# A change to a kernel

A Trainium2 kernel in raw Bass. Each change is traced through the code before it is run; then its result is given, and at the end why.

## The inputs

From the reference program:

~~~python
D_MODEL = 1024
BATCH = 1
SEQ = 2048
DEPTH = 1
DEC_BATCH = 8
DEC_SEQ = 1
PAST_LEN = 2048
PAGE_SIZE = 128
HEAD_DIM = 64
N_HEADS = 8
D_ATT = N_HEADS * HEAD_DIM
D_CONV = D_MODEL - D_ATT
D_MIX = D_ATT + D_CONV
DILATED_CFGS = ((128, 1), (512, 4), (2048, 16))
WIN_MAX = max(w for w, _ in DILATED_CFGS)
ATT_BLK = 128
CONV_W = 31
NUM_BUCKETS = 32
MAX_DISTANCE = WIN_MAX
N_GROUPS = 4
EXPERTS_PER_GROUP = 8
N_EXPERTS = N_GROUPS * EXPERTS_PER_GROUP
TOP_K = 2
D_EXPERT = 512
EXPERT_BLK = 128
EPS = 1e-6
NEG_INF = -1e30
D_IN = 3 * D_ATT + 2 * D_CONV
kernel_name = 'hybrid_dilated_attn_conformer_conv_hmoe_step'
_drawn_inputs = setup_inputs
def setup_inputs(seed: int = 0) -> dict:
    key = jax.random.key(seed)
    ks = jax.random.split(key, 26)
    nrm = lambda k, s, sc: jax.random.normal(k, s, jnp.float32) * sc
    D = D_MODEL
    return {
        'x_prompt': nrm(ks[0], (BATCH, SEQ, D), 1.0),
        'x_sample': nrm(ks[1], (DEC_BATCH, DEC_SEQ, D), 1.0),
        'cache_k': nrm(ks[2], (DEPTH, DEC_BATCH, WIN_MAX, N_HEADS, HEAD_DIM), 1.0),
        'cache_v': nrm(ks[3], (DEPTH, DEC_BATCH, WIN_MAX, N_HEADS, HEAD_DIM), 1.0),
        'state_conv': nrm(ks[4], (DEPTH, DEC_BATCH, CONV_W - 1, D_CONV), 0.5),
        'c_prompt': nrm(ks[5], (BATCH, D), 1.0),
        'c_sample': nrm(ks[6], (DEC_BATCH, D), 1.0),
        'rel_bias': nrm(ks[7], (NUM_BUCKETS, N_HEADS), 0.1),
        'w_ada': nrm(ks[8], (DEPTH, D, 6 * D), 0.5 * D ** -0.5),
        'b_ada': nrm(ks[9], (DEPTH, 6 * D), 0.01),
        'g_norm1': 1.0 + nrm(ks[10], (DEPTH, D), 0.01),
        'w_in': nrm(ks[11], (DEPTH, D, D_IN), D ** -0.5),
        'conv_w': nrm(ks[12], (DEPTH, CONV_W, D_CONV), CONV_W ** -0.5),
        'conv_b': nrm(ks[13], (DEPTH, D_CONV), 0.01),
        'ln_g': 1.0 + nrm(ks[14], (DEPTH, D_CONV), 0.01),
        'ln_b': nrm(ks[15], (DEPTH, D_CONV), 0.01),
        'w_out': nrm(ks[16], (DEPTH, D_MIX, D), D_MIX ** -0.5),
        'g_norm2': 1.0 + nrm(ks[17], (DEPTH, D), 0.01),
        'w_router_group': nrm(ks[18], (DEPTH, D, N_GROUPS), D ** -0.5),
        'b_router_group': nrm(ks[19], (DEPTH, N_GROUPS), 0.01),
        'w_router_expert': nrm(ks[20], (DEPTH, D, N_EXPERTS), D ** -0.5),
        'b_router_expert': nrm(ks[21], (DEPTH, N_EXPERTS), 0.01),
        'w_expert_gate': nrm(ks[22], (DEPTH, N_EXPERTS, D, D_EXPERT), D ** -0.5),
        'w_expert_up': nrm(ks[23], (DEPTH, N_EXPERTS, D, D_EXPERT), D ** -0.5),
        'w_expert_down': nrm(ks[24], (DEPTH, N_EXPERTS, D_EXPERT, D), D_EXPERT ** -0.5),
        'g_final': 1.0 + nrm(ks[25], (D,), 0.01),
    }
def setup_inputs(seed=0):
    import zlib
    import numpy as np
    out = dict(_drawn_inputs(seed))
    spreads = {}
    factors = {'rel_bias': 8.0,
     'b_ada': 3.798,
     'g_norm1': 5.799,
     'conv_b': 8.0,
     'ln_g': 8.0,
     'ln_b': 8.0,
     'g_norm2': 7.69,
     'b_router_group': 8.0,
     'b_router_expert': 15.304,
     'g_final': 32.063}
    for name, (base, spread) in spreads.items():
        noise = np.random.default_rng([zlib.crc32(name.encode()), seed]).standard_normal(out[name].shape)
        drawn = base * np.exp(spread * noise) if base else spread * noise
        out[name] = jnp.asarray(drawn.astype(out[name].dtype))
    for name, factor in factors.items():
        out[name] = (out[name] * factor).astype(out[name].dtype)
    return out
~~~

## The kernel

This version passes the check below. Parts that the changes do not touch are left out, as marked.

~~~python
from contextlib import ExitStack
import math
import numpy as np
import concourse.bass as bass
import concourse.mybir as mybir
from concourse.alu_op_type import AluOpType as ALU
F32 = mybir.dt.float32
F32R = mybir.dt.float32r
I32 = mybir.dt.int32
U32 = mybir.dt.uint32
ACT = mybir.ActivationFunctionType
AX = mybir.AxisListType
ds = bass.ds
P = 128
SEQ = 2048
DEC = 8
D = 1024
KD = D // P
HEADS = 8
DH = 64
DATT = HEADS * DH
DCONV = D - DATT
KC = DCONV // P
DIN = 3 * DATT + 2 * DCONV
TAPS = 31
# ... lines 26 to 28 left out
BUCKETS = 32
GROUPS = 4
PER = 8
NEXP = GROUPS * PER
DEXP = 512
KF = DEXP // P
# ... lines 35 to 38 left out
ROWS = SEQ + DEC
CAP = (ROWS + P - 1) // P * P
MAXBLK = NEXP + (2 * ROWS) // P + 1
VEC = 384
NUMW = DATT + 2 * HEADS
def t5_bucket(dist):
    n = np.maximum(np.asarray(dist), 0)
    half = BUCKETS // 2
# ... lines 47 to 49 left out
def constant_columns():
# ... lines 51 to 73 left out
    parts["lower"] = np.tile((np.arange(NEXP)[None, :] < np.arange(NEXP)[:, None]).reshape(1, -1), (P, 1))
# ... lines 75 to 86 left out
    at, cols = {}, []
    n = 0
    for name, a in parts.items():
        at[name] = (n, a.shape[1])
        cols.append(np.asarray(a, np.float32))
        n += a.shape[1]
    return at, np.ascontiguousarray(np.concatenate(cols, axis=1))
def decoder_step(nc, t, const_at, stop_after=99):
    with ExitStack() as whole:
        def persistent(name, shape, dt=F32):
            return whole.enter_context(nc.sbuf_tensor(name, shape, dt))
        K = persistent("K", [P, t["constants"].shape[1]])
        def const(name, rows=P):
            n, w = const_at[name]
            return K[0:rows, n:n + w]
# ... lines 102 to 143 left out
    def sem(name):
        mine.append(nc.alloc_semaphore(name))
        return mine[-1]
# ... lines 147 to 151 left out
def setup_and_modulation(nc, t, dr, const, K, state, WIN_SB):
    NCH = 6 * D // 512
    with ExitStack() as ctx:
        def sb(name, shape, dt=F32):
            return ctx.enter_context(nc.sbuf_tensor(name, shape, dt))
        def ps(name, shape):
            return ctx.enter_context(nc.psum_tensor(name, shape, F32))
        sem = stage_semaphores(nc, ctx)
        CN = sb("CN", [P, D])
# ... lines 161 to 167 left out
        VE = sb("VE", [HEADS, 3 * VEC])
        Z = sb("Z", [P, NEXP * CAP // P], I32)
        TP = ps("TP0", [P, KD, P])
        MP = ps("MP0", [P, 2, 512])
        BP = ps("BP0", [P, 4, 512])
# ... lines 173 to 181 left out
        with nc.Block() as block:
# ... lines 183 to 228 left out
            def _(dve):
# ... lines 230 to 234 left out
                for b in range(3):
                    last = nc.vector.tensor_copy(VE[:, b * VEC:(b + 1) * VEC], BP[0:HEADS, b, 0:VEC])
# ... lines 237 to 244 left out
            def _(pe):
                pe.wait_ge(consts_in, 16)
                pe.wait_ge(silu_ready, 1)
                for k in range(KD):
                    last = nc.tensor.transpose(TP[:, k], CN[:, k * P:(k + 1) * P], const("ident"))
# ... lines 250 to 265 left out
def input_projection(nc, t, dr, const, WIN_SB):
    with ExitStack() as ctx:
        def sb(name, shape, dt=F32):
            return ctx.enter_context(nc.sbuf_tensor(name, shape, dt))
        def ps(name, shape):
            return ctx.enter_context(nc.psum_tensor(name, shape, F32))
        sem = stage_semaphores(nc, ctx)
# ... lines 273 to 277 left out
        CW, TAPW = sb("CW", [TAPS + 1, DCONV]), sb("TAPW", [P, KC, TAPS + 1])
        GEXT = sb("GEXT", [P, KC, TAPS - 1 + P])
        CONV = sb("CONV", [P, KC, P])
        TP = ps("TP1", [P, KD, P])
        PJ = ps("PJ", [P, 5, 512])
        GT = ps("GT", [P, KC, P])
        mods_in, gain_ready, taps_in = sem("mods_in"), sem("gain_ready"), sem("taps_in")
        taps_psum, taps_ready, ext_zero = sem("taps_psum"), sem("taps_ready"), sem("ext_zero")
        x_in, ssq_ready, ms_ready, rstd_ready = sem("x_in"), sem("ssq_ready"), sem("ms_ready"), sem("rstd_ready")
# ... lines 287 to 297 left out
        with nc.Block() as block:
            @block.sync
            def _(sp):
                for n, which in enumerate((1, 0)):
                    dst = (GAIN, SHIFT)[n]
# ... lines 303 to 436 left out
            def _(pe):
                pe.wait_ge(taps_in, 32)
                for c in range(KC):
                    last = nc.tensor.transpose(GT[:, c, 0:TAPS + 1], CW[:, c * P:(c + 1) * P], const("ident")[0:TAPS + 1, 0:TAPS + 1])
# ... lines 441 to 446 left out
                        mm = nc.tensor.transpose(TP[:, k], H[:, k * P:(k + 1) * P], const("ident"))
# ... lines 448 to 458 left out
                        mm = nc.tensor.transpose(GT[:, c], GLU[:, c * P:(c + 1) * P], const("ident"))
# ... lines 460 to 474 left out
def prompt_attention(nc, t, dr, const):
# ... lines 476 to 486 left out
    HH = HEADS // 2
    branch = [s[1] for s in segments for _ in range(s[2])]
    width = [s[0] for s in segments for _ in range(s[2])]
    shape = [(branch[g], width[g - 1] if g else 0, width[g], width[g + 1] if g + 1 < BLOCKS else 0) for g in range(BLOCKS)]
# ... lines 491 to 505 left out
    with ExitStack() as ctx:
        def sb(name, shape, dt=F32):
            return ctx.enter_context(nc.sbuf_tensor(name, shape, dt))
        def ps(name, shape):
            return ctx.enter_context(nc.psum_tensor(name, shape, F32))
        sem = stage_semaphores(nc, ctx)
# ... lines 512 to 532 left out
        with nc.Block() as block:
            @block.sync
            def _(sp):
# ... lines 536 to 539 left out
                def load(g, seg, j):
                    nk, b, _, r, n = seg
                    n1 = n(j)
                    own, first = (n1 * P, (n1 - nk + 1) * P) if isinstance(n1, int) else (sp.snap(n1 * P), sp.snap((n1 - nk + 1) * P))
# ... lines 544 to 563 left out
            def _(pool):
# ... lines 565 to 575 left out
                def store(g, seg, j):
                    nk, b, _, r, n = seg
                    n1 = n(j)
                    first = pool.snap(n1 * P) if not isinstance(n1, int) else n1 * P
# ... lines 580 to 587 left out
                for n, seg in enumerate(segments):
                    last = seg[2] - 1 if n == len(segments) - 1 else seg[2]
# ... lines 590 to 635 left out
            def _(act):
                def take_probs(g, nk):
                    for u in range(2):
                        act.wait_ge(p_turned, g * 4 + (u + 1) * 2 // nk)
                        nc.scalar.copy(PTS[:, u], TB[u][:]).then_inc(first_pt, 1)
# ... lines 641 to 653 left out
                def take_rows(g):
                    act.wait_ge(pv_done, g + 1)
                    wait(act, o_out, g * 16)
                    nc.scalar.copy(O[:], OP[:]).then_inc(o_taken, 1)
# ... lines 658 to 667 left out
            def _(pe):
# ... lines 669 to 671 left out
                        mm = nc.tensor.transpose(TQ[:, h], QN[:, h * P:(h + 1) * P], const("ident"))
                    mm.then_inc(q_turned, 1)
                def turn_k(g, nk, u):
                    if u == 0:
                        pe.wait_ge(k_in, g * 16 + 16)
                    for n in range(4):
                        pair, k = u * HH // nk + n // nk, n % nk
                        mm = nc.tensor.transpose(TB[u][:, n], KN[:, k, pair * P:(pair + 1) * P], const("ident"))
# ... lines 680 to 693 left out
                        mm = nc.tensor.transpose(TB[u % 2][:, n], PR[head // HH][:, head % HH, k * P:(k + 1) * P], const("ident"))
                    mm.then_inc(p_turned, 2 // nk)
                def values(g, nk, u):
# ... lines 697 to 700 left out
                    for n in range(4):
                        head, k = u * 4 // nk + n // nk, n % nk
                        cols = slice(head // 2 * P, head // 2 * P + P)
# ... lines 704 to 706 left out
                def round_(g, b, before, nk, behind):
# ... lines 708 to 716 left out
                    for n, u in enumerate(range(max(units - 2, 0), units)):
# ... lines 718 to 731 left out
def decode_mixers(nc, t, dr, const, state):
# ... lines 733 to 735 left out
    with ExitStack() as ctx:
        def sb(name, shape, dt=F32):
            return ctx.enter_context(nc.sbuf_tensor(name, shape, dt))
        def ps(name, shape):
            return ctx.enter_context(nc.psum_tensor(name, shape, F32))
        sem = stage_semaphores(nc, ctx)
        R = sb("DROWS", [DEC, 4, DATT])
# ... lines 743 to 746 left out
        P0, P8 = sb("P0", [BH, 1]), sb("P8", [DEC, HEADS])
        PTD, PB, OM = sb("PTD", [P, 3, BH]), sb("PB", [P, 3, HEADS]), sb("OM", [HEADS, DATT])
        ROW, ATT, A0 = sb("ROW", [1, DATT]), sb("ATT", [DEC, DATT]), sb("A0", [DEC, DATT])
        ST, CWR = sb("ST", [4 * TS, 2, DCONV]), sb("CWR", [4 * TS, DCONV])
# ... lines 751 to 756 stand in the diff
        step, exp_ready, p0_ready, p0_out, p8_in = sem("softmax_step"), sem("dexp_ready"), sem("p0_ready"), sem("p0_out"), sem("p8_in")
        p_turned, ptd_ready, pb_ready, od_done, om_ready, or_done, row_ready, row_out, att_in = (sem("p_turned"), sem("ptd_ready"), sem("pb_ready"), sem("od_done"),
                                                                                               sem("om_ready"), sem("or_done"), sem("row_ready"), sem("row_out"), sem("att_in"))
        row_free = sem("row_free")
        cstep, conv_sum, var_ready, rs_ready, th_ready, mix_ready, mix_out, state_out = (sem("cstep"), sem("conv_sum"), sem("var_ready"), sem("rs_ready"), sem("th_ready"),
                                                                                        sem("mix_ready"), sem("mix_out"), sem("state_out"))
        with nc.Block() as block:
            @block.sync
            def _(sp):
                sp.dma_start(R[:], dr["dec"].rearrange("n b c -> b n c")).then_inc(rows_in, 16)
                with sp.Fori(0, DEC) as b:
                    sp.wait_ge(red_done, b + 1)
                    sp.dma_start(QB[:], dr["dec"][0, ds(b, 1), :].to_broadcast([P, DATT])).then_inc(k_in, 16)
                    for n, dil in enumerate(DILATIONS):
                        keys = t["cache_k"][ds(b, 1), (WIN - P * dil) * DATT:].rearrange("a (p x) -> (a p) x", p=P)[:, 0:DATT]
                        sp.dma_start(CK[:, n], keys).then_inc(k_in, 16)
                with sp.Fori(0, DEC) as b:
                    sp.wait_ge(od_done, b + 1)
                    for n, dil in enumerate(DILATIONS):
                        vals = t["cache_v"][ds(b, 1), (WIN - P * dil) * DATT:].rearrange("a (p x) -> (a p) x", p=P)[:, 0:DATT]
# ... lines 777 to 782 stand in the diff
                    pool.dma_start(CWR[b * TS:(b + 1) * TS, :], t["conv_w"][0, 0:TS, :]).then_inc(conv_in, 16)
                pool.dma_start(ST[:], t["state_conv"].rearrange("b (w c) -> (b w) c", w=TS).rearrange("(n r) c -> r n c", n=2)).then_inc(conv_in, 16)
                for dst, src in ((WL, t["conv_w"][0, TS:TAPS, :]), (CB, t["conv_b"]), (LG, t["ln_g"]), (LB, t["ln_b"])):
                    pool.dma_start(dst[:], src.to_broadcast([DEC, DCONV])).then_inc(conv_in, 16)
# ... lines 787 to 798 left out
                with pool.Fori(0, DEC) as b:
                    pool.wait_ge(row_ready, b + 1)
                    pool.dma_start(dr["mix"][ds(b, 1), 0:DATT], ROW[:]).then_inc(row_out, 16)
                    pool.wait_ge(row_out, b * 16 + 16)
                    pool.sem_inc(row_free, 1)
                pool.wait_ge(row_out, 16 * DEC)
                pool.dma_start(ATT[:], dr["mix"][:, 0:DATT]).then_inc(att_in, 16)
                pool.wait_ge(mix_ready, 2)
                pool.dma_start(dr["mix"], MIX[:]).then_inc(mix_out, 16)
                pool.wait_ge(mix_out, 16)
# ... lines 809 to 818 stand in the diff
                dve.wait_ge(rows_in, 16)
                nc.vector.tensor_tensor(QK0[:], R[:, 0], R[:, 1], ALU.mult).then_inc(mul_done, 1)
                dve.wait_ge(mul_done, 1)
                nc.vector.tensor_reduce(S0[:], QK0[:].rearrange("b (h e) -> b h e", e=DH), AX.X, ALU.add).then_inc(s0_done, 1)
                dve.wait_ge(conv_in, 16 * 9)
                nc.vector.tensor_tensor(ST[:], ST[:], CWR[:, None, :].to_broadcast([4 * TS, 2, DCONV]), ALU.mult).then_inc(cstep, 1)
# ... lines 825 to 835 left out
                nc.vector.tensor_scalar(CVN[:], CVN[:], MV[:, 0:1], RS[:], ALU.subtract, ALU.mult).then_inc(cstep, 1)
# ... lines 837 to 842 left out
                with dve.Fori(0, DEC) as b:
                    dve.wait_ge(k_in, b * 64 + 64)
                    nc.vector.tensor_tensor(TMP[:], CK[:], QB[:, None, :].to_broadcast([P, 3, DATT]), ALU.mult).then_inc(mul_done, 1)
                    dve.wait_ge(mul_done, b + 2)
                    nc.vector.tensor_reduce(SC[:, :, ds(b * HEADS, HEADS)], TMP[:].rearrange("p n (h e) -> p n h e", e=DH), AX.X, ALU.add).then_inc(red_done, 1)
# ... lines 848 to 864 left out
                with dve.Fori(0, DEC) as b:
                    dve.wait_ge(od_done, b + 1)
                    nc.vector.tensor_copy(PB[:], PTD[:, :, ds(b * HEADS, HEADS)]).then_inc(pb_ready, 1)
# ... lines 868 to 874 left out
                nc.vector.tensor_tensor(A0[:].rearrange("b (h e) -> b h e", e=DH), R[:, 2].rearrange("b (h e) -> b h e", e=DH),
                                        P8[:, :, None].to_broadcast([DEC, HEADS, DH]), ALU.mult).then_inc(step, 1)
# ... lines 877 to 879 left out
            def _(pe):
                pe.sem_inc(od_done, 1)
                pe.sem_inc(row_free, 1)
# ... lines 883 to 888 left out
                    mm = nc.tensor.transpose(STP[:, n], SC[:, n], const("ident"))
# ... lines 890 to 892 left out
                    mm = nc.tensor.transpose(PTP[:, n], SS[:, n * P:(n + 1) * P], const("ident")[0:BH, 0:BH])
# ... lines 894 to 902 left out
def output_projection_and_routing(nc, t, dr, const, state):
# ... lines 904 to 910 left out
    def there(tile, last=TILES):
# ... lines 912 to 919 left out
    with ExitStack() as ctx:
        def sb(name, shape, dt=F32):
            return ctx.enter_context(nc.sbuf_tensor(name, shape, dt))
        def ps(name, shape):
            return ctx.enter_context(nc.psum_tensor(name, shape, F32))
        sem = stage_semaphores(nc, ctx)
# ... lines 926 to 931 left out
        BS, MV, VE, RS, Y, TH = sb("BS3", [P, 6]), sb("MV3", [P, 2]), sb("VE3", [P, 1]), sb("RS3", [P, 1]), sb("Y3", [P, DCONV]), sb("TH3", [P, DCONV])
# ... lines 933 to 944 left out
        weights_in, mods_in, gain_ready, preset = sem("w3_in"), sem("mods3_in"), sem("gain3_ready"), sem("preset")
        br_in, cc_in, x_in = sem("br_in"), sem("cc_in"), sem("x3_in")
# ... lines 947 to 957 left out
        with nc.Block() as block:
            @block.sync
            def _(sp):
                for n, (dst, part) in enumerate(((GATE, 2), (GAIN, 4), (SHIFT, 3))):
                    sp.dma_start(dst[:, 0], dr["mod"][DEC:DEC + 1, part * D:(part + 1) * D].to_broadcast([P, D])).then_inc(mods_in, 16)
                    sp.dma_start(dst[0:DEC, 1], dr["mod"][0:DEC, part * D:(part + 1) * D]).then_inc(mods_in, 16)
                sp.dma_start(G2[:], t["g_norm2"].to_broadcast([P, D])).then_inc(mods_in, 16)
                sp.dma_start(LNG[:], t["ln_g"].to_broadcast([P, DCONV])).then_inc(mods_in, 16)
                sp.dma_start(LNB[:], t["ln_b"].to_broadcast([P, DCONV])).then_inc(mods_in, 16)
                sp.dma_start(BR[:, 0:GROUPS], t["b_router_group"].to_broadcast([P, GROUPS])).then_inc(mods_in, 16)
                sp.dma_start(BR[:, GROUPS:], t["b_router_expert"].to_broadcast([P, NEXP])).then_inc(mods_in, 16)
                def load(i, row):
                    if not isinstance(i, int):
                        sp.sem_inc(loading, 1)
                    sp.dma_start(NB[:], dr["num"].rearrange("b s c -> s b c")[ds(row, P)]).then_inc(br_in, 16)
                    sp.dma_start(ST[:], dr["stat"].rearrange("b s c -> s b c")[ds(row, P)]).then_inc(br_in, 16)
                    sp.dma_start(CC[:], dr["conv"].rearrange("(c p) s -> p c s", p=P)[:, :, ds(row, P)]).then_inc(cc_in, 16)
                def round_(i):
# ... lines 976 to 985 left out
                    if there(i):
                        n = rows_of(i)
                        src = t["x_sample"][:, 0] if n == DEC else t["x_prompt"][0, ds(row, P)]
# ... lines 989 to 1091 left out
            def _(dve):
# ... lines 1093 to 1138 left out
                def route(i):
                    at = [0]
                    def step(ins):
                        at[0] += 1
                        ins.then_inc(rstep, 1)
                        dve.wait_ge(rstep, i * RST + at[0])
# ... lines 1145 to 1156 left out
                    nc.vector.tensor_tensor(DV[:], V8[:, 1:2], V8[:, 0:1], ALU.subtract).then_inc(gap_ready, 1)
                    step(nc.vector.max_index(I8[:], V8[:], L8[:]))
                    assert at[0] == RST
                def choose(i):
                    nc.vector.tensor_copy(I2[:], I8[:, 0:2]).then_inc(cstep, 1)
                    dve.wait_ge(cstep, i * 5 + 1)
                    stt(EID[:], GF[:].to_broadcast([P, 2]), float(PER), I2[:], ALU.mult, ALU.add).then_inc(cstep, 1)
                    dve.wait_ge(cstep, i * 5 + 2)
                    nc.vector.tensor_tensor(OH[:], const("iota")[:, None, :].to_broadcast([P, 2, NEXP]), EID[:, :, None].to_broadcast([P, 2, NEXP]), ALU.is_equal).then_inc(cstep, 1)
# ... lines 1166 to 1174 left out
                    nc.vector.tensor_copy(state["weight"][:, ds(i, 1)] if not isinstance(i, int) else state["weight"][:, i:i + 1], W1[:, None, :]).then_inc(w_done, 1)
                    nc.vector.tensor_copy(state["expert"][:, ds(i, 1)] if not isinstance(i, int) else state["expert"][:, i:i + 1], EID[:, None, :]).then_inc(w_done, 1)
                def rank(i, rows):
                    dve.wait_ge(rank_done, i + 1)
                    nc.vector.tensor_tensor(CNT[0:rows], CNT[0:rows], A[0:rows], ALU.add).then_inc(counted, 1)
                    nc.vector.tensor_tensor(RSEL[:], OH[:], RP[:, None, :].to_broadcast([P, 2, NEXP]), ALU.mult).then_inc(kstep, 1)
# ... lines 1181 to 1183 left out
                    nc.vector.tensor_copy(state["rank"][:, ds(i, 1)] if not isinstance(i, int) else state["rank"][:, i:i + 1], R2[:, None, :]).then_inc(kstep, 1)
# ... lines 1185 to 1211 left out
            def _(pe):
# ... lines 1213 to 1217 left out
                        mm = nc.tensor.transpose(CP[:, c], CC[:, c], const("ident"))
# ... lines 1219 to 1226 left out
                        mm = nc.tensor.transpose(TPS[:, k], MIX[:, k * P:(k + 1) * P], const("ident"))
                    mm.then_inc(mix_turned, 1)
                def project(i):
# ... lines 1230 to 1232 left out
                    for n in range(D // 512):
                        for k in range(KD):
                            mm = nc.tensor.matmul(OP[:, n * 512:(n + 1) * 512], MT[:, k], WO[:, k, n * 512:(n + 1) * 512], start=k == 0, stop=k == KD - 1)
                    mm.then_inc(proj_done, 1)
                def logits(i):
                    pe.wait_ge(h2_ready, i + 1)
                    for k in range(KD):
                        mm = nc.tensor.transpose(HPS[:, k], H2[:, k * P:(k + 1) * P], const("ident"))
# ... lines 1241 to 1244 left out
                    for k in range(KD):
                        mm = nc.tensor.matmul(LP[:], H2T[:, k], WR[:, k], start=k == 0, stop=k == KD - 1)
# ... lines 1247 to 1252 left out
                    nc.tensor.matmul(RP[:], const("before", rows), A[0:rows], start=True, stop=False)
# ... lines 1254 to 1271 left out
def experts(nc, t, dr, const, state):
    with ExitStack() as ctx:
        def sb(name, shape, dt=F32):
            return ctx.enter_context(nc.sbuf_tensor(name, shape, dt))
        def ps(name, shape):
            return ctx.enter_context(nc.psum_tensor(name, shape, F32))
# ... lines 1278 to 1285 stand in the diff
        LO = [sb(f"LO{n}", [P, KD * DEXP], F32R) for n in range(3)]
# ... lines 1287 to 1297 stand in the diff
        step, table_ready = sem("table_step"), sem("table_ready")
        def tables(dve):
            at = [0]
            def then(ins):
                at[0] += 1
                ins.then_inc(step, 1)
                dve.wait_ge(step, at[0])
            then(nc.vector.tensor_tensor(CMP[:], state["count"][:, :, None].to_broadcast([P, NEXP, 16]),
                                         const("thresholds")[:, None, :].to_broadcast([P, NEXP, 16]), ALU.is_gt))
            then(nc.vector.tensor_reduce(NBLK[:], CMP[:], AX.X, ALU.add))
            then(nc.vector.tensor_scalar(NBLK[:], NBLK[:], 1.0, None, ALU.add))
            then(nc.vector.tensor_tensor(LOW[:], const("lower").rearrange("p (a b) -> p a b", b=NEXP), NBLK[:, None, :].to_broadcast([P, NEXP, NEXP]), ALU.mult))
            then(nc.vector.tensor_reduce(START[:], LOW[:], AX.X, ALU.add))
            then(nc.vector.tensor_tensor(END[:], START[:], NBLK[:], ALU.add))
            then(nc.vector.tensor_copy(table[:, 0:NEXP], START[:]))
            nc.vector.tensor_copy(table[:, NEXP:], END[:]).then_inc(table_ready, 1)
            dve.wait_ge(table_ready, 1)
        def destinations(dve):
            at = [7]
            def then(ins):
                at[0] += 1
                ins.then_inc(step, 1)
                dve.wait_ge(step, at[0])
            expert = state["expert"][:].rearrange("p t n -> p (t n)")
            then(nc.vector.tensor_tensor(SEL[:], const("iota")[:, None, :].to_broadcast([P, ALLT * 2, NEXP]),
                                         expert[:, :, None].to_broadcast([P, ALLT * 2, NEXP]), ALU.is_equal))
            then(nc.vector.tensor_tensor(SEL[:], SEL[:], START[:, None, :].to_broadcast([P, ALLT * 2, NEXP]), ALU.mult))
            then(nc.vector.tensor_reduce(BASE[:], SEL[:], AX.X, ALU.add))
            then(nc.vector.scalar_tensor_tensor(out=state["dest"][:].rearrange("p t n -> p (t n)"), in0=BASE[:], scalar=float(P),
                                                in1=state["rank"][:].rearrange("p t n -> p (t n)"), op0=ALU.mult, op1=ALU.add))
        def bounds(engine, e):
            first = engine.value_load(table[0:1, ds(e, 1)], min_val=0, max_val=MAXBLK)
            end = engine.value_load(table[0:1, ds(e + NEXP, 1)], min_val=1, max_val=MAXBLK)
            return first, end
        def first_and_last(engine, e):
            first, end = bounds(engine, e)
            return first, engine.snap(end - 1)
        raw = [w[:].rearrange("p k n -> p (k n)") for w in (W1, W3, W2)]
        come = (w1_in, w3_in, w2_in)
        with nc.Block() as block:
            @block.sync
            def _(sp):
# ... lines 1340 to 1352 stand in the diff
                    pool.wait_ge(x_turned, b + 1)
                    pool.sem_inc(fetching, 1)
                    pool.indirect_dma_start(XG[:], None, dr["h2"], bass.IndirectOffsetOnAxis(ap=IDX[:].bitcast(U32), axis=0)).then_inc(x_in, 16)
                pool.wait_ge(table_ready, 1)
                with pool.Fori(0, NEXP) as e:
                    first, end = bounds(pool, e)
                    with pool.Fori(first, end) as b:
                        slot = nc.s_assert_within(pool.snap(e * CAP + (b - first) * P), 0, NEXP * CAP - P,
                                                  skip_runtime_bounds_check_because="an expert's blocks stay inside its CAP slots")
                        pool.dma_start(IDX[:], dr["slot"][ds(slot, P), :]).then_inc(idx_in, 16)
                        pool.wait_ge(idx_in, b * 16 + 16)
                        gather(b)
                        pool.wait_ge(x_in, b * 16 + 16)
                blocks = pool.value_load(table[0:1, 2 * NEXP - 1:2 * NEXP], min_val=1, max_val=MAXBLK)
                gather(blocks)
# ... lines 1368 to 1406 stand in the diff
                    with act.If(last > first):
                        with act.Fori(first, last) as b:
                            block_(b, lambda n: None)
                    block_(last, lambda n: upper(n, e + 1))
# ... lines 1411 to 1500 stand in the diff
            return ctx.enter_context(nc.sbuf_tensor(name, shape, dt))
        sem = stage_semaphores(nc, ctx)
        GATE, GF = sb("GATE6", [P, 2, D]), sb("GF6", [P, D])
# ... lines 1504 to 1507 left out
        x_in, y1_in, y2_in, out_out = ([sem(f"{n}6_{p}") for p in range(2)] for n in ("x_in", "y1_in", "y2_in", "out_out"))
# ... lines 1509 to 1512 left out
        def weight(tile, n, rows):
            return state["weight"][0:rows, ds(tile, 1), n:n + 1].rearrange("p a n -> p (a n)")
        with nc.Block() as block:
            @block.sync
            def _(sp):
                for p in range(2):
                    sp.dma_start(X[:, p], dr["x2"][p * P:(p + 1) * P]).then_inc(x_in[p], 16)
                sp.dma_start(GATE[:, 0], dr["mod"][DEC:DEC + 1, 5 * D:].to_broadcast([P, D])).then_inc(mods_in, 16)
                sp.dma_start(GATE[0:DEC, 1], dr["mod"][0:DEC, 5 * D:]).then_inc(mods_in, 16)
                sp.dma_start(GF[:], t["g_final"].to_broadcast([P, D])).then_inc(mods_in, 16)
                with sp.Fori(0, PAIRS - 1) as i:
                    for p in range(2):
                        row, ahead = sp.snap((i * 2 + p) * P), sp.snap((i * 2 + p + 2) * P)
                        sp.wait_ge(sum_ready, i * 2 + p + 1)
                        sp.dma_start(X[:, p], dr["x2"][ds(ahead, P)]).then_inc(x_in[p], 16)
                        sp.wait_ge(out_ready, i * 2 + p + 3)
                        sp.dma_start(t["y_prompt"][ds(row, P)], OUT[:, p]).then_inc(out_out[p], 16)
                sp.wait_ge(sum_ready, TILES - 1)
                sp.dma_start(X[0:DEC, 0], dr["x2"][SEQ:]).then_inc(x_in[0], 16)
# ... lines 1532 to 1539 left out
            def _(pool):
                def fetch(p, tile, rows):
                    pool.tensor_copy(DST[:, p], state["dest"][:, ds(tile, 1)].rearrange("p a n -> p (a n)")).then_inc(dst_ready, 1)
                    pool.wait_ge(dst_ready, tile + 1)
                    pool.sem_inc(fetching, 1)
                    for n, (y, come) in enumerate(((Y1, y1_in), (Y2, y2_in))):
                        pool.indirect_dma_start(y[0:rows, p], None, dr["y"], bass.IndirectOffsetOnAxis(ap=DST[0:rows, p, n:n + 1], axis=0)).then_inc(come[p], 16)
# ... lines 1547 to 1563 left out
            def _(act):
                for p in range(2):
                    act.sem_inc(out_out[p], 16)
                def first(i, p, tile, rows):
# ... lines 1568 to 1586 left out
            def _(dve):
                dve.sem_inc(out_ready, 2)
                def add(i, p, tile, rows, which):
# ... lines 1590 to 1596 left out
                    dve.wait_ge(x_in[p], i * 16 + 16)
# ... lines 1598 to 1634 left out
    for name, shape in OUTPUTS.items():
# ... lines 1636 to 1646 left out
~~~

## The check

Each version is built for the chip and then run in the instruction-level simulator with its race detector on. The run must end, and the outputs must be finite and agree with the reference within bounds. A version can fail by a data race, a semaphore race, a deadlock, NaN or inf, wrong values, a read of memory that it has not written, or a refusal by the build. The simulator fills memory that was never written with NaN and refuses most reads of bytes that still belong to an earlier tile. The race detector takes semaphore waits and drains, with what follows from them, as order. Queue order serves between TensorE's matmuls and transposes, except in the row-tile case below; on another engine it does not order a compute instruction's write after an earlier compute instruction's read, whatever the distance. It also counts as data races, when nothing orders them, two engines on one PSUM bank and 32-partition quadrant, reads included; two matmuls from different row tiles of one tiling mode into one bank and quadrant; and two Pool instructions in which different Q7 cores both read or both write the same 16 partitions, the cores being counted from each operand's start partition. A wait on an engine's compute instruction covers its earlier compute instructions. Most reads of SBUF or PSUM bytes last written under another tensor's name are refused, padding included.

## Change 1, to the kernel above

~~~diff
--- before.py
+++ after.py
@@ -751,6 +751,8 @@
         WL, CB, LG, LB = sb("WL", [DEC, DCONV]), sb("CB", [DEC, DCONV]), sb("LGD", [DEC, DCONV]), sb("LBD", [DEC, DCONV])
         CVN, BS, MV, VE, RS, TH = sb("CVN", [DEC, DCONV]), sb("BSD", [DEC, 6]), sb("MVD", [DEC, 2]), sb("VED", [DEC, 1]), sb("RSD", [DEC, 1]), sb("THD", [DEC, DCONV])
         MIX = sb("MIXD", [DEC, D])
+        NOROWS = sb("NOROWS", [P, D])
+        norows_set, norows_out = sem("norows_set"), sem("norows_out")
         STP, PTP, OD, OR, CP = ps("STP", [BH, 3, P]), ps("PTP", [P, 3, BH]), ps("OD", [HEADS, DATT]), ps("OR", [P, DATT]), ps("CP", [DEC, DCONV])
         rows_in, conv_in, k_in, v_in = sem("rows_in"), sem("conv_in"), sem("dk_in"), sem("dv_in")
         mul_done, red_done, s_turned, s0_done, n0_out, n0_in = sem("mul_done"), sem("red_done"), sem("s_turned"), sem("s0_done"), sem("n0_out"), sem("n0_in")
@@ -777,6 +779,7 @@
                         sp.dma_start(CV[:, n], vals).then_inc(v_in, 16)
             @block.gpsimd
             def _(pool):
+                pool.memset(NOROWS[:], 0.0).then_inc(norows_set, 1)
                 pool.dma_start(t["new_conv_sample"][:, 0:(TS - 1) * DCONV], t["state_conv"][:, DCONV:]).then_inc(state_out, 16)
                 pool.dma_start(t["new_conv_sample"][:, (TS - 1) * DCONV:], dr["dec"][3]).then_inc(state_out, 16)
                 for b in range(4):
@@ -809,10 +812,14 @@
                 pool.wait_ge(state_out, 32)
             @block.scalar
             def _(act):
+                act.wait_ge(norows_set, 1)
+                spare = MAXBLK - NEXP
+                act.dma_start(dr["y"][NEXP * P:].rearrange("(b p) d -> p b d", p=P), NOROWS[:, None, :].to_broadcast([P, spare, D])).then_inc(norows_out, 16)
                 act.wait_ge(cstep, 8)
                 nc.scalar.activation(TH[:], CVN[:], ACT.Tanh, scale=0.5).then_inc(th_ready, 1)
                 act.wait_ge(step, 4)
                 nc.scalar.activation(PE_[:], SS[:], ACT.Exp, bias=NMD[:], scale=1.0, accum_out=LD[:]).then_inc(exp_ready, 1)
+                act.wait_ge(norows_out, 16)
             @block.vector
             def _(dve):
                 dve.sem_inc(red_done, 1)
@@ -1278,8 +1285,6 @@
         sem = stage_semaphores(nc, ctx)
         W1, W3, W2 = sb("W1E", [P, KD, DEXP]), sb("W3E", [P, KD, DEXP]), sb("W2E", [P, KF, D])
         fetching = sem("fetching")
-        NOROWS = sb("NOROWS", [P, D])
-        norows_set, norows_out = sem("norows_set"), sem("norows_out")
         IDX, XG, XH, XL = sb("IDX", [P, 1], I32), sb("XG", [P, D]), sb("XH", [P, KD, P], F32R), sb("XL", [P, KD, P], F32R)
         S, G, GH, GL, Y = sb("SE", [P, DEXP]), sb("GE5", [P, DEXP]), sb("GH", [P, KF, P], F32R), sb("GL", [P, KF, P], F32R), sb("YE", [P, D])
         HI = [sb(f"HI{n}", [P, KD * DEXP], F32R) for n in range(3)]
@@ -1287,11 +1292,12 @@
         HALF = KD * DEXP // 2
         hi_ready, lo_ready = ([sem(f"{x}_ready{n}") for n in range(3)] for x in ("hi", "lo"))
         xh_ready, gh_ready = sem("xh_ready"), sem("gh_ready")
-        XP, AP_, BP, GP, YP = ps("XP", [P, KD, P]), ps("AE", [P, DEXP]), ps("BE5", [P, DEXP]), ps("GP", [P, KF, P]), ps("YP", [P, D])
-        w1_in, w3_in, w2_in, idx_in, x_in = sem("gate_w_in"), sem("up_w_in"), sem("down_w_in"), sem("idx_in"), sem("xg_in")
-        x_turned, xt_ready, a_done, b_done, s_ready, g_ready, g_turned, gt_ready, y_done, y_right, y_left, y_out = (
-            sem("x_turned"), sem("xt_ready"), sem("a_done"), sem("b_done"), sem("s_ready"), sem("g_ready"), sem("g_turned"), sem("gt_ready"), sem("y_done"),
-            sem("y_right"), sem("y_left"), sem("yrows_out"))
+        XP, AP_, BP, GP, YP = ps("XP", [P, KD, P]), ps("AE", [P, DEXP]), ps("BE5", [P, DEXP]), [ps(f"GP{half}", [P, 2, P]) for half in range(2)], ps("YP", [P, D])
+        w1_in, w3_in, w2_in = ([sem(f"{x}_w_in{half}") for half in range(2)] for x in ("gate", "up", "down"))
+        idx_in, x_in = sem("idx_in"), sem("xg_in")
+        x_turned, xl_ready, a_done, b_done, s_ready, g_ready, g_turned, gl_ready, y_done, y_taken, y_out = (
+            sem("x_turned"), sem("xl_ready"), sem("a_done"), sem("b_done"), sem("s_ready"), sem("g_ready"), sem("g_turned"), sem("gl_ready"), sem("y_done"),
+            sem("y_taken"), sem("yrows_out"))
         table = state["blocks"]
         CMP, NBLK, LOW, START, END = sb("CMP", [P, NEXP, 16]), sb("NBLK", [P, NEXP]), sb("LOW", [P, NEXP, NEXP]), sb("START", [P, NEXP]), sb("END", [P, NEXP])
         SEL, BASE = sb("SEL", [P, ALLT * 2, NEXP]), sb("BASE", [P, ALLT * 2])
@@ -1340,13 +1346,18 @@
                 w1, w3 = (t[n][0].rearrange("e (k p) f -> e p k f", p=P) for n in ("w_expert_gate", "w_expert_up"))
                 w2 = t["w_expert_down"][0].rearrange("e (k p) d -> e p k d", p=P)
                 weights = ((W1, w1, w1_in), (W3, w3, w3_in), (W2, w2, w2_in))
+                def half_of(ap, half):
+                    k = ap.shape[1] // 2
+                    return ap[:, half * k:half * k + k]
                 for dst, src, come in weights:
-                    sp.dma_start(dst[:], src[0]).then_inc(come, 16)
+                    for half in range(2):
+                        sp.dma_start(half_of(dst[:], half), half_of(src[0], half)).then_inc(come[half], 16)
                 with sp.Fori(1, NEXP) as e:
                     split = sp.snap(e * 2)
                     for n, (dst, src, come) in enumerate(weights):
-                        sp.wait_ge(lo_ready[n], split)
-                        sp.dma_start(dst[:], src[ds(e, 1)].rearrange("a p k f -> (a p) k f")).then_inc(come, 16)
+                        for half in range(2):
+                            sp.wait_ge(lo_ready[n], sp.snap(split - 1) if half == 0 else split)
+                            sp.dma_start(half_of(dst[:], half), half_of(src[ds(e, 1)].rearrange("a p k f -> (a p) k f"), half)).then_inc(come[half], 16)
             @block.gpsimd
             def _(pool):
                 def gather(b):
@@ -1368,39 +1379,38 @@
             @block.scalar
             def _(act):
                 act.sem_inc(y_out, 16)
-                act.sem_inc(y_left, 1)
+                act.sem_inc(y_taken, 2)
+                act.sem_inc(gh_ready, 2)
                 act.wait_ge(table_ready, 1)
                 blocks = act.value_load(table[0:1, 2 * NEXP - 1:2 * NEXP], min_val=1, max_val=MAXBLK)
                 def take_x(b):
                     act.wait_ge(x_turned, b + 2)
                     nc.scalar.copy(XH[:], XP[:]).then_inc(xh_ready, 1)
                 def upper(n, e):
-                    act.wait_ge(come[n], e * 16 + 16)
                     for half in range(2):
+                        act.wait_ge(come[n][half], e * 16 + 16)
                         cols = slice(half * HALF, half * HALF + HALF)
                         nc.scalar.copy(HI[n][:, cols], raw[n][:, cols]).then_inc(hi_ready[n], 1)
-                for n in range(3):
-                    upper(n, 0)
+                upper(0, 0)
                 take_x(0)
-                act.wait_ge(norows_set, 1)
-                with act.Fori(blocks, MAXBLK) as b:
-                    act.dma_start(dr["y"][ds(act.snap(b * P), P)], NOROWS[:]).then_inc(norows_out, 16)
+                upper(1, 0)
+                upper(2, 0)
                 def block_(b, split):
                     row = act.snap(b * P)
                     act.wait_ge(a_done, b + 2)
                     nc.scalar.activation(S[:], AP_[:], ACT.Silu).then_inc(s_ready, 1)
                     split(0)
-                    act.wait_ge(g_turned, b + 1)
-                    nc.scalar.copy(GH[:], GP[:]).then_inc(gh_ready, 1)
+                    for half in range(2):
+                        act.wait_ge(g_turned, b * 2 + half + 3)
+                        nc.scalar.copy(GH[:, half * 2:half * 2 + 2], GP[half][:]).then_inc(gh_ready, 1)
                     take_x(b + 1)
                     split(1)
-                    act.wait_ge(y_done, b + 2)
                     act.wait_ge(y_out, b * 16 + 16)
-                    nc.scalar.copy(Y[:, 0:D // 2], YP[:, 0:D // 2]).then_inc(y_left, 1)
-                    act.wait_ge(y_left, b + 2)
-                    act.wait_ge(y_right, b + 2)
+                    for half in range(2):
+                        act.wait_ge(y_done, b * 2 + half + 3)
+                        nc.scalar.copy(Y[:, half * 512:half * 512 + 512], YP[:, half * 512:half * 512 + 512]).then_inc(y_taken, 1)
+                    act.wait_ge(y_taken, b * 2 + 4)
                     act.dma_start(dr["y"][ds(row, P)], Y[:]).then_inc(y_out, 16)
-                    act.sem_inc(norows_out, 16)
                     split(2)
                 with act.Fori(0, NEXP - 1) as e:
                     first, last = first_and_last(act, e)
@@ -1411,90 +1421,107 @@
                 first, end = bounds(act, NEXP - 1)
                 with act.Fori(first, end) as b:
                     block_(b, lambda n: None)
-                act.wait_ge(norows_out, MAXBLK * 16)
                 act.wait_ge(y_out, blocks * 16 + 16)
-                act.sem_inc(y_left, 1)
+                act.sem_inc(y_taken, 1)
             @block.vector
             def _(dve):
-                dve.sem_inc(y_right, 1)
-                nc.vector.memset(NOROWS[:], 0.0).then_inc(norows_set, 1)
                 tables(dve)
-                destinations(dve)
-                def lower(n, e, halves=(0, 1)):
-                    for half in halves:
+                def lower(n, e):
+                    for half in range(2):
                         dve.wait_ge(hi_ready[n], e * 2 + half + 1)
                         cols = slice(half * HALF, half * HALF + HALF)
                         nc.vector.tensor_tensor(LO[n][:, cols], raw[n][:, cols], HI[n][:, cols], ALU.subtract).then_inc(lo_ready[n], 1)
                 def rest_x(b):
                     dve.wait_ge(xh_ready, b + 1)
-                    nc.vector.tensor_tensor(XL[:], XP[:], XH[:], ALU.subtract).then_inc(xt_ready, 1)
+                    nc.vector.tensor_tensor(XL[:], XP[:], XH[:], ALU.subtract).then_inc(xl_ready, 1)
                 def block_(b, split):
-                    split(0, (0,))
                     dve.wait_ge(s_ready, b + 1)
                     dve.wait_ge(b_done, b + 2)
-                    nc.vector.tensor_tensor(G[:], S[:], BP[:], ALU.mult).then_inc(g_ready, 1)
-                    dve.wait_ge(gh_ready, b + 1)
-                    nc.vector.tensor_tensor(GL[:], GP[:], GH[:], ALU.subtract).then_inc(gt_ready, 1)
+                    for half in range(2):
+                        cols = slice(half * 256, half * 256 + 256)
+                        nc.vector.tensor_tensor(G[:, cols], S[:, cols], BP[:, cols], ALU.mult).then_inc(g_ready, 1)
+                    for half in range(2):
+                        pair = slice(half * 2, half * 2 + 2)
+                        dve.wait_ge(gh_ready, b * 2 + half + 3)
+                        nc.vector.tensor_tensor(GL[:, pair], GP[half][:], GH[:, pair], ALU.subtract).then_inc(gl_ready, 1)
                     rest_x(b + 1)
-                    split(0, (1,))
-                    split(1, (0, 1))
-                    dve.wait_ge(y_done, b + 2)
-                    dve.wait_ge(y_out, b * 16 + 16)
-                    nc.vector.tensor_copy(Y[:, D // 2:], YP[:, D // 2:]).then_inc(y_right, 1)
-                    split(2, (0, 1))
-                for n in range(3):
-                    lower(n, 0)
+                    for n in range(3):
+                        split(n)
+                lower(0, 0)
                 rest_x(0)
+                lower(1, 0)
+                lower(2, 0)
+                destinations(dve)
                 with dve.Fori(0, NEXP - 1) as e:
                     first, last = first_and_last(dve, e)
                     with dve.If(last > first):
                         with dve.Fori(first, last) as b:
-                            block_(b, lambda n, halves: None)
-                    block_(last, lambda n, halves: lower(n, e + 1, halves))
+                            block_(b, lambda n: None)
+                    block_(last, lambda n: lower(n, e + 1))
                 first, end = bounds(dve, NEXP - 1)
                 with dve.Fori(first, end) as b:
-                    block_(b, lambda n, halves: None)
+                    block_(b, lambda n: None)
             @block.tensor
             def _(pe):
-                for s in (x_turned, a_done, b_done, y_done):
-                    pe.sem_inc(s, 1)
-                def turn_x(b):
-                    pe.wait_ge(x_in, b * 16 + 16)
+                for s, n in ((x_turned, 1), (a_done, 1), (b_done, 1), (g_turned, 2), (y_done, 2)):
+                    pe.sem_inc(s, n)
+                def turn_x(ks):
+                    for k in ks:
+                        mm = nc.tensor.transpose(XP[:, k], XG[:, k * P:(k + 1) * P], const("ident"))
+                    return mm
+                def turn_g(half):
+                    for n in range(2):
+                        k = half * 2 + n
+                        mm = nc.tensor.transpose(GP[half][:, n], G[:, k * P:(k + 1) * P], const("ident"))
+                    mm.then_inc(g_turned, 1)
+                def into_hidden(out, x, w, n, first=False, last=False):
                     for k in range(KD):
-                        mm = nc.tensor.transpose(XP[:, k], XG[:, k * P:(k + 1) * P], const("ident"))
-                    mm.then_inc(x_turned, 1)
+                        mm = nc.tensor.matmul(out, x[:, k], w[n][:, k * DEXP:(k + 1) * DEXP], start=first and k == 0, stop=last and k == KD - 1)
+                    return mm
+                def into_rows(half, g, w, ks, first=False, last=False):
+                    for k in ks:
+                        mm = nc.tensor.matmul(YP[:, half * 512:half * 512 + 512], g[:, k], w[2][:, k * D + half * 512:k * D + half * 512 + 512],
+                                              start=first and k == ks[0], stop=last and k == ks[-1])
+                    return mm
                 pe.wait_ge(table_ready, 1)
-                def products(out, x, k, n, cols, first, last):
-                    hi, lo = x
-                    for at, (a, w) in enumerate(((hi, HI[n]), (lo, HI[n]), (hi, LO[n]))):
-                        mm = nc.tensor.matmul(out, a[:, k], w[:, cols], start=first and at == 0, stop=last and at == 2)
-                    return mm
-                turn_x(0)
+                pe.wait_ge(x_in, 16)
+                turn_x(range(KD)).then_inc(x_turned, 1)
                 with pe.Fori(0, NEXP) as e:
                     first, end = bounds(pe, e)
                     with pe.Fori(first, end) as b:
+                        pe.wait_ge(hi_ready[0], e * 2 + 2)
+                        pe.wait_ge(xh_ready, b + 1)
+                        into_hidden(AP_[:], XH, HI, 0, first=True)
+                        pe.wait_ge(xl_ready, b + 1)
+                        into_hidden(AP_[:], XL, HI, 0)
                         pe.wait_ge(lo_ready[0], e * 2 + 2)
-                        pe.wait_ge(xt_ready, b + 1)
-                        for k in range(KD):
-                            mm = products(AP_[:], (XH, XL), k, 0, slice(k * DEXP, (k + 1) * DEXP), k == 0, k == KD - 1)
-                        mm.then_inc(a_done, 1)
+                        into_hidden(AP_[:], XH, LO, 0, last=True).then_inc(a_done, 1)
+                        pe.wait_ge(hi_ready[1], e * 2 + 2)
+                        into_hidden(BP[:], XH, HI, 1, first=True)
+                        into_hidden(BP[:], XL, HI, 1)
                         pe.wait_ge(lo_ready[1], e * 2 + 2)
-                        for k in range(KD):
-                            mm = products(BP[:], (XH, XL), k, 1, slice(k * DEXP, (k + 1) * DEXP), k == 0, k == KD - 1)
-                        mm.then_inc(b_done, 1)
-                        turn_x(b + 1)
-                        pe.wait_ge(g_ready, b + 1)
-                        for k in range(KF):
-                            mm = nc.tensor.transpose(GP[:, k], G[:, k * P:(k + 1) * P], const("ident"))
-                        mm.then_inc(g_turned, 1)
+                        into_hidden(BP[:], XH, LO, 1, last=True).then_inc(b_done, 1)
+                        pe.wait_ge(x_in, b * 16 + 32)
+                        turn_x(range(6))
+                        pe.wait_ge(g_ready, b * 2 + 1)
+                        turn_g(0)
+                        turn_x(range(6, KD)).then_inc(x_turned, 1)
+                        pe.wait_ge(g_ready, b * 2 + 2)
+                        turn_g(1)
+                        pe.wait_ge(hi_ready[2], e * 2 + 2)
+                        pe.wait_ge(y_taken, b * 2 + 2)
+                        pe.wait_ge(gh_ready, b * 2 + 3)
+                        into_rows(0, GH, HI, (0, 1), first=True)
+                        into_rows(1, GH, HI, (0, 1), first=True)
+                        pe.wait_ge(gh_ready, b * 2 + 4)
+                        into_rows(0, GH, HI, (2, 3))
+                        into_rows(1, GH, HI, (2, 3))
+                        pe.wait_ge(gl_ready, b * 2 + 2)
+                        for half in range(2):
+                            into_rows(half, GL, HI, range(KF))
                         pe.wait_ge(lo_ready[2], e * 2 + 2)
-                        pe.wait_ge(gt_ready, b + 1)
-                        pe.wait_ge(y_right, b + 1)
-                        pe.wait_ge(y_left, b + 1)
-                        for n in range(D // 512):
-                            for k in range(KF):
-                                mm = products(YP[:, n * 512:(n + 1) * 512], (GH, GL), k, 2, slice(k * D + n * 512, k * D + n * 512 + 512), k == 0, k == KF - 1)
-                        mm.then_inc(y_done, 1)
+                        for half in range(2):
+                            into_rows(half, GH, LO, range(KF), last=True).then_inc(y_done, 1)
 def combine_and_normalise(nc, t, dr, const, state):
     with ExitStack() as ctx:
         def sb(name, shape, dt=F32):
~~~

### Trace

**1. Hunks, in order.**
- Decode buffers: adds `NOROWS` [128,1024] (4 KiB) and semaphores `norows_set`, `norows_out`.
- Decode Pool: a memset of `NOROWS`. Decode ACT: one DMA of it to `dr["y"][NEXP*P:]`, and a final wait.
- Experts buffers: `NOROWS` goes. `GP` becomes two [128,2,128] tensors, the `w*_in` semaphores become pairs, and `xl_ready`, `gl_ready`, `y_taken` replace the older names.
- SP: weights load in halves.
- ACT: new preamble, `GP` copied in halves, all of `YP` copied on ACT.
- DVE: `G` and `GL` in halves, `destinations` later, `lower` at the end of a block.
- PE: products regrouped by term, `turn_x` split 6 and 2, `turn_g` per half, two interleaved `YP` groups.

**2. The zero rows.** MAXBLK = 32 + 4112//128 + 1 = 65, so `spare` = 33. From row 4096 to row 8320 are 4224 rows = 33·128. The removed loop wrote rows up to 65·128. Both sides are [128,33,1024]. The DRAM side carries the strides, and the SBUF side steps partitions only in dim 0, with a zero step in dim 1. The Trainium skill allows a source to repeat. Descriptors are 128·33/16 = 264 per engine of 4 KiB runs, far below 65,535. The declared extent of `dr["y"]` is on a line left out; the printed uses fit 65 blocks.

**3. Does each row of `y` still get a value?** Before, blocks `blocks..64` were zeroed. Now 32..64 are zeroed earlier, and 0..blocks-1 are written by experts. `NBLK` adds 1 to every expert, so `blocks` ≥ 32 and 0..31 are always written. Could a late zero overwrite a real row? `act.wait_ge(norows_out, 16)` ends ACT's decode part, so the zeros have landed before the later stage. The memset precedes the DMA through `norows_set`. Closed.

**4. PSUM room.** Experts: XP 2 banks, AE 1, BE5 1, GP0 and GP1, YP 2. With a bank each for the GPs the total is 8 of 8, which fits. Might GP0 and GP1 share a bank, so that PE's `turn_g(1)` meets ACT's copy of `GP[0]`? In decode, STP is 1536 B and PTP 768 B ahead of the full-bank OD. Dense packing would put OD at 2304, across a bank, where one matmul output may not lie. So the allocator does not pack densely. That it gives every tensor its own bank is consistent with this but is not shown by a printed line; some doubt remains.

**5. SP loads.** At e=1, `split` = 2. Half 0 waits `lo_ready[n]` ≥ 1, half 1 waits ≥ 2. `lower(n,0)` raises it to 1 after half 0 and 2 after half 1, each after `hi_ready`, so ACT's read of that half is also done. At e=31 the values are 61 and 62. `half_of` gives k 0..3 or 4..7 of W1 (2048 columns) and k 0..1 of W2 (2·1024 = 2048), matching `HALF`. DVE may still be reading half 1 while half 0 reloads; the bytes are disjoint. `upper` waits `come[n][half]` ≥ e·16+16, one DMA per value on each semaphore, and the next is issued only after that wait has passed. Closed.

**6. Preamble.** DVE runs `tables`; Pool then gathers; PE waits `x_in` ≥ 16, turns, and `x_turned` = 2. ACT: `upper(0,0)`, then `take_x(0)` waits 2. DVE: `lower(0,0)`, `rest_x(0)` waits `xh_ready` ≥ 1, then `lower(1,0)`, `lower(2,0)`. ACT goes on to `upper(1,0)` and `upper(2,0)` without waiting on DVE. No cycle. `tables` contains seven `then` calls, so `at = [7]` in the moved `destinations` still fits. It reads START, which nothing rewrites.

**7. PE block b=0.** Waits: `hi_ready[0]` 2, `xh_ready` 1, `xl_ready` 1, `lo_ready[0]` 2. Then `a_done` = 2, `b_done` = 2. Next `x_in` ≥ 32, six transposes, `g_ready` ≥ 1, `turn_g(0)` giving `g_turned` 3, two transposes giving `x_turned` 3, `g_ready` ≥ 2, `turn_g(1)` giving 4. ACT waits `a_done` 2, then `g_turned` 3 and 4, and its copies raise `gh_ready` to 3 and 4 above the initial 2. `take_x(1)` waits `x_turned` 3. DVE waits `gh_ready` 3 and 4, and `gl_ready` reaches 2, which PE awaits. `y_done` goes 3, 4; ACT awaits those; `y_taken` goes 3, 4. Block 1 awaits `y_taken` ≥ 4. For b=40: PE awaits `y_taken` 82 and `gl_ready` 82, while `y_done` reaches 83 and 84, as ACT expects.

**8. Overwrites of operands.**
- XP for b+1: PE passed `xh_ready` and `xl_ready` b+1, so both readers are finished.
- XH and XL for b+1: behind `x_turned` b+3, after all A and B products. DVE's own read of XH(b) precedes the `xl_ready` that PE awaited.
- AP_ for b+1: PE passed `g_ready`, which DVE raised after `s_ready`. BP: `g_ready` 2b+2 covers both reads. S: ACT's next write awaits `a_done` b+3, behind that same `g_ready`.
- G: DVE's next write awaits `b_done`, later in PE order than both `turn_g`. GP: PE passed `gh_ready` and `gl_ready` of the previous block. GH and GL: next writes sit behind `g_turned` and `b_done` of the next block, after every YP product.
- XG: `gather(b+1)` awaits `x_turned` b+2, raised by the second part of the turn, so all eight slices have been read.

**9. HI and LO across experts.** `upper(0,e+1)` comes after `a_done` of the last block, when HI[0] and LO[0] are used up. `upper(1)` follows `take_x(b+1)`, after B. `upper(2)` follows `y_done` 2b+4. `lower(n)` waits on the matching `hi_ready`, so LO inherits this. Does DVE holding in `lower(2,e+1)` block PE's YP? PE needs `gl_ready` 2b+2 and `lo_ready[2]` of expert e, both raised earlier. PE needs `xl_ready` for the next block, and `rest_x` stands before the splits. ACT's `upper(0,e+1)` needs SP loads gated by `lo_ready` of expert e, all raised before this block. No cycle.

**10. YP and Y.** Half 0 and half 1 lie in separate banks, each with one `start` at k=0 and one `stop` on the last LO product. Interleaving therefore clears no other group's bits. ACT reads bank half 0 after `y_done` 2b+3 while PE writes the other bank. `act.wait_ge(y_out, b*16+16)` precedes the Y writes, and `y_taken` 2b+4 precedes the DMA. All three terms GH·HI, GL·HI and GH·LO run over k 0..3, as before; likewise the A and B products over k 0..7.

**11. Dead names and legality.** `xt_ready`, `gt_ready`, `y_left`, `y_right` appear on no remaining printed line. Pool touches only SBUF and DRAM. The experts stage has no more semaphores than before and 4 KiB less SBUF. The final `sem_inc(y_taken, 1)` comes after every PE wait on it has been satisfied.

**12. Weighing.** No fault is met. The riskiest new access is PE's `turn_g(1)` beside ACT's copy of `GP[0]`. It rests on the two GP tensors having a bank each, which the decode PSUM layout supports without proving. The early zeroing closes through `act.wait_ge(norows_out, 16)` and `blocks` ≥ 32. The forecast is a pass.

Verdict before the run: it passes the check (chance of passing: 84 in 100).

### Result

The version passed the check. It also gave the right result on a Trainium2 chip.

## Why change 1 passed

A near version failed with a data race:

~~~text
PsumBankConflict: PSUM bank conflict (core 0): Activation READ(GP) and the earlier PE WRITE(GP) both use PSUM bank 4, partitions 0-31, and nothing orders them: the earlier instruction is PE instruction #3955 and engine Activation is only synchronized with PE instructions through #3951.
Prior Instruction I-5277 :  PE Matmult out=[dt.float32@GP_set+384:[[512, 128], [1, 128]]] in=[dt.float32@K_set:[[4613, 128], [1, 128]], dt.float32@GE5_set+384:[[512, 128], [1, 128]]] start_tensor_calc=True stop_tensor_calc=True is_transpose=True tile_size=(128, 128) tile_position=(0, 0)  update:S[g_turned]++1
[cut]
~~~

From that version to this one (the hunks that bear on the fault; 3 others are left out):

~~~diff
--- before.py
+++ after.py
@@ -1286,5 +1293,5 @@
         hi_ready, lo_ready = ([sem(f"{x}_ready{n}") for n in range(3)] for x in ("hi", "lo"))
         xh_ready, gh_ready = sem("xh_ready"), sem("gh_ready")
-        XP, AP_, BP, GP, YP = ps("XP", [P, KD, P]), ps("AE", [P, DEXP]), ps("BE5", [P, DEXP]), ps("GP", [P, KF, P]), ps("YP", [P, D])
+        XP, AP_, BP, GP, YP = ps("XP", [P, KD, P]), ps("AE", [P, DEXP]), ps("BE5", [P, DEXP]), [ps(f"GP{half}", [P, 2, P]) for half in range(2)], ps("YP", [P, D])
         w1_in, w3_in, w2_in = ([sem(f"{x}_w_in{half}") for half in range(2)] for x in ("gate", "up", "down"))
         idx_in, x_in = sem("idx_in"), sem("xg_in")
@@ -1396,5 +1403,5 @@
                     for half in range(2):
                         act.wait_ge(g_turned, b * 2 + half + 3)
-                        nc.scalar.copy(GH[:, half * 2:half * 2 + 2], GP[:, half * 2:half * 2 + 2]).then_inc(gh_ready, 1)
+                        nc.scalar.copy(GH[:, half * 2:half * 2 + 2], GP[half][:]).then_inc(gh_ready, 1)
                     take_x(b + 1)
                     split(1)
@@ -1437,5 +1444,5 @@
                         pair = slice(half * 2, half * 2 + 2)
                         dve.wait_ge(gh_ready, b * 2 + half + 3)
-                        nc.vector.tensor_tensor(GL[:, pair], GP[:, pair], GH[:, pair], ALU.subtract).then_inc(gl_ready, 1)
+                        nc.vector.tensor_tensor(GL[:, pair], GP[half][:], GH[:, pair], ALU.subtract).then_inc(gl_ready, 1)
                     rest_x(b + 1)
                     for n in range(3):
@@ -1464,6 +1471,7 @@
                     return mm
                 def turn_g(half):
-                    for k in (half * 2, half * 2 + 1):
-                        mm = nc.tensor.transpose(GP[:, k], G[:, k * P:(k + 1) * P], const("ident"))
+                    for n in range(2):
+                        k = half * 2 + n
+                        mm = nc.tensor.transpose(GP[half][:, n], G[:, k * P:(k + 1) * P], const("ident"))
                     mm.then_inc(g_turned, 1)
                 def into_hidden(out, x, w, n, first=False, last=False):
~~~

The easiest place to break is the split of the `GP` hand-over. ACT waits `g_turned, b * 2 + half + 3`, so for half 0 its copy may start when `turn_g(0)` is finished, while PE goes on to `turn_g(1)` after only `g_ready`. Nothing orders those two.

They are safe because `[ps(f"GP{half}", [P, 2, P]) for half in range(2)]` makes two tensors that get different banks. XP 2, AE 1, BE5 1, GP0 1, GP1 1 and YP 2 fill all 8.

The near version has one `GP` of [P, KF, P], 2 KiB, exactly one bank. Its message names bank 4, a PE write at `GP_set+384` with `update:S[g_turned]++1` (the k=3 transpose that ends `turn_g(1)`) and an Activation read of GP. The read is the half 0 copy of `GP[:, half * 2:half * 2 + 2]`: Activation is synchronized only through PE instruction #3951, before the write #3955, while the half 1 copy waits for that write's own `g_turned` increment. The columns are disjoint, but the rule counts bank and 32-partition quadrant. The PSUM page and the check both state this, and the message applies it. DVE's read of the first pair for `GL` had the same exposure.

In the kernel before the change, a single `g_turned` increment after all four transposes kept PE out of the bank.

The trace in hindsight. The forecast was right. Step 4 decided it: it asked whether `turn_g(1)` meets ACT's copy of `GP[0]` in one bank. Step 12 named the same pair as the riskiest. Step 4 inferred separate banks from the decode layout, where 1536 + 768 = 2304 would put OD across a bank end at 4096. It marked the rest as doubt. The pass settles that, since two 1 KiB tensors in one bank would leave the same unordered pair.

Step 2 left the extent of `dr["y"]` to a left-out line; the pass settles that 65 blocks fit. Recounted: 33 spare blocks, 264 data descriptors per engine, `y_done` 83 and 84 at b=40, and 19 semaphores on each side of the renamed and split group, with `norows_set` and `norows_out` counted on the old side.

To carry over. When a PSUM hand-over between PE and another engine is split so that PE writes the second part while the first is read, check that the parts lie in different banks or different 32-partition quadrants; disjoint columns of one bank and quadrant still collide.
